# A change to a kernel

A Trainium2 kernel in raw Bass. Each change is traced through the code before it is run; then its result is given, and at the end why.

## The inputs

From the reference program:

~~~python
D_MODEL = 1024
BATCH = 1
SEQ = 1024
DEPTH = 1
CHUNK = 64
N_MEM = 256
EPS = 1e-6
GLA_HEADS = 4
GLA_DK = 64
GLA_DV = 128
GLA_WIDTH = GLA_HEADS * GLA_DV
GLA_KW = GLA_HEADS * GLA_DK
GATE_RANK = 16
GATE_TAU = 16.0
SG_WIDTH = D_MODEL - GLA_WIDTH
SG_GROUPS = 4
SG_GROUP_CH = SG_WIDTH // SG_GROUPS
SG_BLOCK = 128
X_HEADS = 4
X_HEAD_DIM = D_MODEL // X_HEADS
D_FF = -(-8 * D_MODEL // (3 * 256)) * 256
OFF_Q = 0
OFF_K = OFF_Q + GLA_KW
OFF_V = OFF_K + GLA_KW
OFF_G = OFF_V + GLA_WIDTH
OFF_A = OFF_G + GLA_WIDTH
OFF_U = OFF_A + GATE_RANK
OFF_SV = OFF_U + SG_WIDTH
D_IN = OFF_SV + SG_WIDTH
kernel_name = "hybrid_gla_gmlp_memxattn_sandwich"
_drawn_inputs = setup_inputs
def setup_inputs(seed: int = 0) -> dict:
    key = jax.random.key(seed)
    ks = jax.random.split(key, 24)
    L = DEPTH
    def w(k, shape, fan_in):
        return jax.random.normal(k, shape, jnp.float32) * (fan_in ** -0.5)
    def gain(k, shape):
        return 1.0 + 0.02 * jax.random.normal(k, shape, jnp.float32)
    def small(k, shape):
        return 0.02 * jax.random.normal(k, shape, jnp.float32)
    return {
        "x": jax.random.normal(ks[0], (BATCH, SEQ, D_MODEL), jnp.float32),
        "mem": jax.random.normal(ks[1], (BATCH, N_MEM, D_MODEL), jnp.float32),
        "norm_mix_pre": gain(ks[2], (L, D_MODEL)),
        "w_in": w(ks[3], (L, D_MODEL, D_IN), D_MODEL),
        "w_gate_up": w(ks[4], (L, GATE_RANK, GLA_KW), GATE_RANK),
        "b_gate": 0.5 + 0.1 * jax.random.normal(ks[5], (L, GLA_KW), jnp.float32),
        "gla_onorm": gain(ks[6], (L, GLA_WIDTH)),
        "sg_ln_g": gain(ks[7], (L, SG_WIDTH)),
        "sg_ln_b": small(ks[8], (L, SG_WIDTH)),
        "w_spatial": 0.5 * w(ks[9], (L, SG_GROUPS, SG_BLOCK, SG_BLOCK), SG_BLOCK),
        "b_spatial": gain(ks[10], (L, SG_GROUPS, SG_BLOCK)),
        "w_out": w(ks[11], (L, GLA_WIDTH + SG_WIDTH, D_MODEL), GLA_WIDTH + SG_WIDTH),
        "norm_mix_post": gain(ks[12], (L, D_MODEL)),
        "norm_x_pre": gain(ks[13], (L, D_MODEL)),
        "norm_mem": gain(ks[14], (L, D_MODEL)),
        "w_xq": w(ks[15], (L, D_MODEL, D_MODEL), D_MODEL),
        "w_xkv": w(ks[16], (L, D_MODEL, 2 * D_MODEL), D_MODEL),
        "w_xo": w(ks[17], (L, D_MODEL, D_MODEL), D_MODEL),
        "norm_x_post": gain(ks[18], (L, D_MODEL)),
        "norm_ffn_pre": gain(ks[19], (L, D_MODEL)),
        "w_ffn_gu": w(ks[20], (L, D_MODEL, 2 * D_FF), D_MODEL),
        "w_ffn_down": w(ks[21], (L, D_FF, D_MODEL), D_FF),
        "norm_ffn_post": gain(ks[22], (L, D_MODEL)),
    }
def setup_inputs(seed=0):
    import zlib
    import numpy as np
    out = dict(_drawn_inputs(seed))
    spreads = {}
    factors = {'gla_onorm': 5.458,
     'sg_ln_g': 8.0,
     'sg_ln_b': 8.0,
     'b_spatial': 5.197,
     'norm_mix_post': 3.613,
     'norm_x_pre': 4.205,
     'norm_mem': 2.992,
     'norm_x_post': 13.821,
     'norm_ffn_pre': 11.247,
     'norm_ffn_post': 22.961}
    for name, (base, spread) in spreads.items():
        noise = np.random.default_rng([zlib.crc32(name.encode()), seed]).standard_normal(out[name].shape)
        drawn = base * np.exp(spread * noise) if base else spread * noise
        out[name] = __import__('jax').numpy.asarray(drawn.astype(out[name].dtype))
    for name, factor in factors.items():
        out[name] = (out[name] * factor).astype(out[name].dtype)
    return out
~~~

## The kernel

This version passes the check below. Parts that the changes do not touch are left out, as marked.

~~~python
from contextlib import ExitStack
import concourse.bass as bass
from concourse import mybir
F32 = mybir.dt.float32
F32R = mybir.dt.float32r
ACT = mybir.ActivationFunctionType
ALU = mybir.AluOpType
AX = mybir.AxisListType
P = 128
EPS = 1e-6
CHUNK = 64
HEADS = 4
DK, DV = 64, 128
RANK = 16
GATE_TAU = 16.0
# ... lines 16 to 18 left out
def build(nc, x, x_t, mem, mem_t, w_in, w_a, w_gate_up, b_gate, sg_ln_g, sg_ln_b,
          w_spatial, w_out, norm_mix_post, w_xq, w_xkv,
          w_xo, norm_x_post, norm_ffn_pre, w_ffn_gu, w_ffn_down, norm_ffn_post, out):
    _, T, D = x.shape
    NM = mem.shape[1]
    KT, TT, MT = D // P, T // P, NM // P
    CW = 512
    GW = HEADS * DV
    KW = HEADS * DK
# ... lines 28 to 40 left out
    t_dram = [{name: nc.dram_tensor(f"block_{st}_{name}", [2, P, 2 * CW], F32, kind="Internal").ap()
# ... lines 42 to 86 left out
    STEPS = []
# ... lines 88 to 154 left out
        at = {("xq", 1): [("xq", 0, j) for j in (0, 2, 4, 6)],
              ("xv", 0): [("xq", 1, j) for j in (1, 2, 4, 5)]}.get((name, b))
# ... lines 157 to 186 left out
    with ctx:
        base = (nc.sbuf_base + 63) // 64 * 64
        K = 1024
        at = {}
# ... lines 191 to 197 left out
        def place(name, shape, dt, offset):
            return nc.alloc_sbuf_tensor_at(name, shape, dt, offset=offset)
        def little(name, shape, dt=F32):
            size = 4
            for s in shape[1:]:
                size *= s
            o = small[0]
            small[0] += (size + 31) // 32 * 32
            assert small[0] <= nc.sbuf_usable_end, small[0] - nc.sbuf_usable_end
            return place(name, shape, dt, o)
# ... lines 208 to 212 left out
        raw_act = place("raw_act", [P, KT, T], F32, at["act_hi"])
        memT_raw = place("memT_raw", [P, KT, NM], F32, at["act_hi"])
        xT_raw = place("xT_raw", [P, KT, T], F32, at["act_lo"])
# ... lines 216 to 220 left out
        wo_raw = place("wo_raw", [P, KT, CW], F32, at["w_lo"] + 16 * K)
        b_at = [(at["raw"], at["raw"] + 4 * K), (at["raw"] + 8 * K, at["gain"]),
                (at["w_lo"], at["w_lo"] + 4 * K), (at["w_lo"] + 8 * K, at["w_lo"] + 12 * K)]
# ... lines 224 to 226 left out
        s_at = {"s1": at["w_lo"] + 16 * K, "s2": at["w_hi"] + 16 * K, "s3": at["w_hi"]}
        s_hi = {n: place(n + "_hi", [P, 4, CW], F32R, o)[:, :, :] for n, o in s_at.items()}
        s_lo = {n: place(n + "_lo", [P, 4, CW], F32R, o + 8 * K)[:, :, :] for n, o in s_at.items()}
        s_raw = {n: place(n + "_raw", [P, 4, CW], F32, o + 8 * K)[:, :, :] for n, o in s_at.items()}
# ... lines 231 to 234 left out
        kv_lo = place("kv_lo", [P, 2 * KT, NM], F32R, at["resid"] + 16 * K)
        half = place("half", [P, TT, CW], F32, at["half"])
        memT_hi = place("memT_hi", [P, KT, NM], F32R, at["half"])
        memT_lo = place("memT_lo", [P, KT, NM], F32R, at["half"] + 8 * K)
# ... lines 239 to 245 stand in the diff
        stage = place("stage", [P, 3, CW], F32, at["gain"])
        stage_a = [place(f"stage_a{i}", [P, CW], F32, at["act_hi"] + (24 + 2 * i) * K) for i in range(3)]
        a_rows = place("a_rows", [P, 2, P], F32, at["spare"])
        stage_b = place("stage_b", [P, 3, CW], F32, at["half"] + 8 * K)
        wa_hi, wa_lo = (w[:, CNO[("qk", 0)] % 2, :, KW - RANK:KW] for w in (w_hi, w_lo))
        wsT = little("wsT", [P, HEADS, P])
        ident = little("ident", [P, P])
# ... lines 253 to 258 stand in the diff
        NVEC = sum(w for _, w in VECTORS)
        mem_first = place("mem_first", [P, NVEC + 4 * NM], F32, at["columns"])
        columns = mem_first[:, 0:NVEC]
        assert 4 * NVEC == at["act_hi"] - at["columns"]
# ... lines 263 to 270 left out
        mhalf = little("mhalf", [P, 4])
        ss = little("ss", [P, 2, 4])
        ssh = little("ssh", [P, TT])
        var = little("var", [P, 4])
        rstd = little("rstd", [P, 4, 4])
        mem_rstd, x_rstd, x_eps = little("mem_rstd", [P, MT]), little("x_rstd", [P, TT]), little("x_eps", [P, TT])
        bn = little("bn", [P, 6])
        mv = little("mv", [P, 2, 2])
        top = little("top", [P, 2, 2])
        den = little("den", [P, 2, 2])
        wraw = [[place("wraw0", [P, 2, CW], F32, at["raw"]), place("wraw1", [P, 2, CW], F32, at["raw"] + 4 * K)],
                [place("wraw2", [P, 2, CW], F32, at["resid"] + 16 * K), place("wraw3", [P, 2, CW], F32, at["tok"])]]
        gain_pre = place("gain_pre", [P, D], F32, at["raw"] + 8 * K)
        t2 = [place(f"t2_{i}", [P, CW], F32, at["gain"] + 2 * i * K) for i in range(2)]
# ... lines 285 to 355 left out
        def z_psum(t):
            return ps[:, (Z, O)[t % 2], 0:KW]
# ... lines 358 to 366 left out
        def sem(name):
            return ctx.enter_context(nc.semaphore(name))
        raw_landed = [sem(f"raw_landed{i}") for i in range(NRAW_DEEP)]
        gu_landed = [raw_landed[2 * i:2 * i + 2] for i in range(3)]
        small_landed, part_landed = sem("small_landed"), sem("part_landed")
# ... lines 372 to 375 left out
        consts = sem("consts")
# ... lines 377 to 381 left out
        ws_landed, ws_ready = sem("ws_landed"), sem("ws_ready")
        hi_split, lo_split = sem("hi_split"), sem("lo_split")
        squared, rstd_ready, xh_ready = sem("squared"), sem("rstd_ready"), sem("xh_ready")
        tr_done, tr_hi, tr_lo, tr_lower = sem("tr_done"), sem("tr_hi"), sem("tr_lo"), sem("tr_lower")
# ... lines 386 to 391 stand in the diff
        u_done, state_ready, o_done, gla_ready = (sem("u_done"), sem("state_ready"), sem("o_done"),
                                                  sem("gla_ready"))
        bn_ready, ln_ready, sg_done, mix_ready = sem("bn_ready"), sem("ln_ready"), sem("sg_done"), sem("mix_ready")
        b_landed, b_hi_done, b_lo_done = [sem(f"b_landed{i}") for i in range(4)], sem("b_hi_done"), sem("b_lo_done")
# ... lines 396 to 437 left out
        def bank(n, w=CW):
            return ps[:, n % MM_BANKS, 0:w]
# ... lines 440 to 498 left out
        def _(sp):
# ... lines 500 to 522 left out
            def block_in(q):
# ... lines 524 to 528 left out
                if name in ("p1", "p2", "p3"):
                    src = w_in[v + {"p1": 0, "p2": 2, "p3": 6}[name] + h]
                else:
                    t = {"p6": "t2", "p5": "t1", "p7": "t3", "p4": "t4"}[name]
                    sp.wait_ge(t_summed, 128 * st + {"t1": 48, "t2": 80, "t3": 96, "t4": 128}[t])
                    src = t_dram[st][t][h]
# ... lines 535 to 674 left out
        def _(pool):
            own = [0]
            def link(ins):
                own[0] += 1
                ins.then_inc(pool_own, 1)
                pool.wait_ge(pool_own, own[0])
# ... lines 681 to 684 left out
            pool.memset(wg[:, :], 0.0).then_inc(pool_own, 1)
            own[0] = 5
            pool.wait_ge(pool_own, 5)
            pool.affine_select(out=ident[:, :], in_=ident[:, :], compare_op=ALU.not_equal, fill=1.0,
                               base=0, pattern=[[-1, P]], channel_multiplier=1).then_inc(consts, 1)
            link(pool.affine_select(out=later[:, :], in_=later[:, :], compare_op=ALU.is_gt, fill=0.0,
                                    base=0, pattern=[[-1, P]], channel_multiplier=1))
            pool.memset(later[CHUNK:P, 0:CHUNK], 0.0).then_inc(consts, 1)
            pool.memset(inchunk[0:CHUNK, 0:1], 1.0).then_inc(consts, 1)
            pool.memset(inchunk[CHUNK:P, 1:2], 1.0).then_inc(consts, 1)
            pool.wait_ge(consts, 4)
            def rstd_of(job):
# ... lines 697 to 701 left out
                else:
                    pool.wait_ge(squared, squares(job))
                    s = squares(job) - 1
                    if kind == "gla":
                        n = 4
                        link(pool.tensor_scalar(var[:, 0:4], ss[:, s % 2, 0:4], x_eps[:, t:t + 1], None, ALU.add))
                    else:
# ... lines 709 to 713 left out
                        link(pool.tensor_scalar(var[:, 0:1], ss[:, s % 2, 0:1], other, EPS,
# ... lines 715 to 719 left out
                elif kind == "x":
                    dst = x_rstd[:, t:t + 1]
                    link(pool.tensor_scalar(x_eps[:, t:t + 1], var[:, 0:1], EPS, None, ALU.mult))
# ... lines 723 to 725 left out
            def store(n):
# ... lines 727 to 729 left out
                    pool.wait_ge(free_act, free_count(SNO["xo", b, r], "act"))
                else:
                    pool.wait_ge(free_dve, free_count(SNO["xq", b, r], "dve"))
                pool.dma_start((o_dram if o else s_dram)[4 * b + r // 2][:, r % 2 * CW:(r % 2 + 1) * CW],
# ... lines 734 to 740 stand in the diff
                return ap.rearrange("j p n -> p j n")
            def block_sum(st, r):
                t, v = t_dram[st], (4, 12)[st]
                b11, b21, b12, b22 = (w_in[v + o:v + o + 2] for o in (0, 2, 4, 6))
                dst, src, add = (("t1", b11, False), ("t3", b22, False), ("t1", b12, True), ("t2", t["t1"], False),
# ... lines 746 to 748 left out
                if add:
                    pool.dma_start(rows(t[dst]), rows(src), accum_op=ALU.add).then_inc(t_summed, 16)
                else:
                    pool.dma_start(rows(t[dst]), rows(src)).then_inc(t_summed, 16)
            for n in range(len(STEPS)):
                if n == X_SUMMED:
                    for no in range(9):
# ... lines 756 to 762 stand in the diff
                for t in X_SQUARE.get(n, ()):
                    rstd_of(("x", t))
                if n in at_step:
                    store(at_step[n])
            pool.wait_ge(squared, squares(("x", 7)))
            pool.memset(state[:, 1, 1, :, :], 0.0).then_inc(consts, 1)
            pool.wait_ge(consts, 7)
# ... lines 770 to 777 left out
            pool.tensor_tensor(out=s_raw["s3"], in0=s_raw["s3"], in1=s_tmp["s3"],
                               op=ALU.subtract).then_inc(s3_made, 1)
# ... lines 780 to 794 left out
            for i in range(FT):
# ... lines 796 to 818 left out
                pool.tensor_tensor(out=s2b, in0=p5, in1=r11, op=ALU.subtract).then_inc(pool_sums, 1)
# ... lines 820 to 822 left out
                pool.tensor_tensor(out=s4b, in0=u2, in1=s2b, op=ALU.subtract).then_inc(pool_sums, 1)
# ... lines 824 to 833 left out
        def _(act):
            own = [0]
            def link(ins):
                own[0] += 1
                ins.then_inc(act_own, 1)
                act.wait_ge(act_own, own[0])
# ... lines 840 to 856 left out
            def in_square(g):
# ... lines 858 to 860 left out
                if kind == "mem" or t + 2 < TT:
                    u = t if kind == "mem" else t + 2
                    act.dma_start(tok[:, t % 2, :], xd[u]).then_inc(tok_landed[t % 2], 16)
            def tr_evac(g):
# ... lines 865 to 869 left out
                if g[0] == "xn3":
# ... lines 871 to 874 left out
                    if t < 4:
                        act.wait_ge(x_back[t], 32)
                        halves = ps[:, b0:b0 + 2, :].rearrange("p b (k n) -> p k b n", k=KT)
                        nc.scalar.activation(resid[:, t, :].rearrange("p (k b n) -> p k b n", k=KT, b=2), halves,
                                             ACT.Copy).then_inc(x_raw, 1)
                        nc.scalar.activation(act_hi[:, :, cols].rearrange("p k (b n) -> p k b n", b=2), halves,
                                             ACT.Copy).then_inc(tr_hi, 2)
                    else:
                        act.wait_ge(x_back[t], 32)
                        nc.scalar.activation(resid[:, t, 0:CW].rearrange("p (a n) -> p a n", a=4), both[:, 0:4, :],
                                             ACT.Copy).then_inc(tr_hi, 1)
# ... lines 886 to 888 left out
                        nc.scalar.activation(act_hi[:, 4:8, cols], both[:, 4:8, :], ACT.Copy).then_inc(tr_hi, 1)
                    return
                for b in range(2):
                    nc.scalar.activation(tr_target(g, b, True), tr_bank(g, b), ACT.Copy).then_inc(tr_hi, 1)
# ... lines 893 to 896 left out
            def gate(t):
                act.wait_ge(z_read, t + 1)
                zt = resid[:, t, 0:KW]
# ... lines 900 to 902 left out
            def evac(n):
                kind, b, t = STEPS[n]
                if kind in ("xk", "xv"):
                    act.wait_ge(mm_done, n + 1)
                    f = 4 * b + t + (KT if kind == "xv" else 0)
                    nc.scalar.activation(kv_hi[:, f, :], bank(n, NM), ACT.Copy).then_inc(kv_hi_done, 1)
                elif kind == "xo":
# ... lines 910 to 915 left out
                    nc.scalar.activation(stage_of(m), bank(n), ACT.Copy,
                                         scale=mem_rstd[:, t % MT:t % MT + 1]).then_inc(free_act, 1)
                elif kind == "k":
                    act.wait_ge(mm_done, n + 1)
                    if t == 0:
                        act.wait_ge(consts, 6)
# ... lines 922 to 929 stand in the diff
                        gate(t - 2)
                elif kind in ("vg", "su"):
                    block_evac(n, int(kind == "su"), BLOCKS[b], t)
                elif kind in ("wo", "o"):
                    act.wait_ge(mm_done, n + 1)
                    if b == 0:
                        act.wait_ge(xx_act, 24)
                        m = y_first(kind, t)
                        nc.scalar.activation(JUNK, bank(n), ACT.Square, scale=D ** -0.5,
                                             accum_out=ssh[:, t:t + 1]).then_inc(y_squared, 1)
                        act.wait_ge(y_squared, m)
                    else:
                        square((kind + "_y", t), [bank(n)])
                elif kind == "s":
                    act.wait_ge(top_ready, 8 * b + t + 1)
                    dst = half[:, t, :] if b == 0 else tok[:, t % 2, 0:CW]
                    if b == 1 and t >= 2:
                        act.wait_ge(tr_done, TRNO["probs", t - 2] + 1)
                    for h in range(2):
                        ins = nc.scalar.activation(dst[:, h * NM:(h + 1) * NM], bank(n)[:, h * NM:(h + 1) * NM],
                                                   ACT.Exp, bias=top[:, t % 2, h:h + 1], scale=XD ** -0.5,
# ... lines 951 to 955 left out
            def block_evac(n, st, name, i):
                lo, up = x_rstd[:, i:i + 1], x_rstd[:, 4 + i:5 + i]
# ... lines 958 to 961 left out
                if name == "p1":
# ... lines 963 to 967 left out
                    nc.scalar.activation(half[:, i, :], ps[:, i, :], ACT.Copy, scale=lo).then_inc(xx_act, 1)
                    if st == 0 and i < 2:
                        gate(TT - 2 + i)
                elif name == "p6":
                    act.wait_ge(gla_ready if st else kdec_ready, i + 1)
                    nc.scalar.activation(resid[:, i, cs], ps[:, i, :], ACT.Copy, scale=lo).then_inc(xx_act, 1)
                elif name == "p5":
                    act.wait_ge(gla_ready if st else kdec_ready, 5 + i)
                    nc.scalar.activation(resid[:, 4 + i, cs], rolling(i), ACT.Copy, scale=up).then_inc(rl_act, 1)
                else:
                    if st:
                        act.wait_ge(u_done, 5 + i)
                    nc.scalar.activation(half[:, 4 + i, :], ps[:, i, :], ACT.Gelu_apprx_tanh if st else ACT.Copy,
                                         scale=up).then_inc(xx_act, 1)
            def block_finish(st, name, i):
# ... lines 983 to 991 left out
                elif name == "p7":
                    act.wait_ge(xx_dve, 4 * st + i + 1)
                    v = resid[:, 4 + i, cs]
                    nc.scalar.activation(v, v, ACT.Gelu_apprx_tanh if st else ACT.Silu, scale=-1.0).then_inc(
                        u_ready if st else g_ready, 1)
            def suffix(t):
                act.wait_ge(suf_done, t + 1)
                b = suf_psum(t)
                nc.scalar.activation(resid[:, t, KW:2 * KW], ps[:, b, 0:KW], ACT.Exp,
                                     scale=1.0 / GATE_TAU).then_inc(act_own, 1)
                nc.scalar.activation(decay[:, t, :], ps[:, b, KW:KW + 4], ACT.Exp,
                                     scale=1.0 / GATE_TAU).then_inc(suf_read, 1)
                own[0] += 1
            def readout(t):
# ... lines 1006 to 1010 left out
                nc.scalar.activation(resid[:, t, CW:D].rearrange("p (a b n) -> p b a n", a=2, b=2),
                                     ps[:, U:O + 1, 2 * P:2 * P + 2 * DV].rearrange("p b (a n) -> p b a n", a=2),
                                     ACT.Copy).then_inc(o_read, 1)
                act.wait_ge(o_read, t + 1)
                square(("gla", t), [o_row(t, h) for h in range(HEADS)], spare[:, :])
            def block_split(q):
# ... lines 1017 to 1023 left out
                nc.scalar.activation(b_hi[q % 4][:, :, :], b_raw[q % 4][:, :, :], ACT.Copy).then_inc(b_hi_done, 1)
            def s1_scale():
                act.wait_ge(xt_landed[0], 48)
                for k in range(4):
                    v = s_tmp["s1"][:, k, :]
                    nc.scalar.activation(v, v, ACT.Copy, scale=pre["mix"][:, 4 + k:5 + k]).then_inc(s1_scaled, 1)
            def s_split(name):
                if name == "s3":
                    act.wait_ge(s3_made, 1)
                    for k in range(4):
                        nc.scalar.activation(s_hi[name][:, k, :], s_raw[name][:, k, :], ACT.Copy,
                                             scale=pre["mix"][:, k:k + 1]).then_inc(s_hi_done, 1)
                    return
                act.wait_ge(s_made, 4 * S_NO[name] + 4)
                nc.scalar.activation(s_hi[name], s_raw[name], ACT.Copy).then_inc(s_hi_done, 1)
# ... lines 1039 to 1041 left out
            def ring_in(n):
# ... lines 1043 to 1051 left out
                nc.scalar.activation(w_hi[:, 1, n % RING, :], b_of(kind, i), ACT.Copy).then_inc(ring_hi, 1)
            def pair_in(n):
# ... lines 1054 to 1061 left out
                nc.scalar.activation(pair_at(m, True), pairs[n % 4], ACT.Copy).then_inc(ring_hi, 2)
            def sum1_in(t):
                act.wait_ge(s1_sum, t - 3)
                act.wait_ge(resid_ready, TT + (4 if t < 7 else 8))
                nc.scalar.activation(sums12_hi[:, t - 4, 0:4, :], resid[:, t, 0:CW].rearrange("p (a n) -> p a n", a=4),
                                     ACT.Copy).then_inc(s1_hi, 1)
            def sum2_in(t):
                act.wait_ge(s2_sum, t - 3)
                nc.scalar.activation(sums12_hi[:, t - 4, 4:8, :], resid[:, t, CW:D].rearrange("p (a n) -> p a n", a=4),
                                     ACT.Copy).then_inc(s2_hi, 1)
# ... lines 1072 to 1110 left out
            def xt_split(k):
# ... lines 1112 to 1119 left out
                nc.scalar.activation(act_hi[:, k, :], xT_raw[:, k, :], ACT.Copy,
                                     scale=pre["mix"][:, k:k + 1]).then_inc(xt_hi, 1)
            nc.scalar.preload_act_table_set("natural_log_exp_and_others")
            for h in range(2):
                act.wait_ge(mem_landed[h], 16)
                for k in ((0, 1), (4, 5, 6, 7))[h]:
                    nc.scalar.activation(memT_hi[:, k, :], mem_raw(k), ACT.Copy,
                                         scale=pre["mem"][:, k:k + 1]).then_inc(mem_hi, 1)
# ... lines 1128 to 1228 left out
        def _(dve):
            own = [0]
            def link(ins):
                own[0] += 1
                ins.then_inc(dve_own, 1)
                dve.wait_ge(dve_own, own[0])
            def xh(g):
# ... lines 1236 to 1239 left out
                src = resid[:, t, :]
# ... lines 1241 to 1244 left out
                if kind == "xn3":
                    dve.wait_ge(gains_landed, 80)
                    nc.vector.scalar_tensor_tensor(out=tok[:, t % 2, :], in0=src, scalar=r, in1=gain_pre[:, :],
                                                   op0=ALU.mult, op1=ALU.mult).then_inc(xh_ready, 1)
                    return
                nc.vector.tensor_scalar(tok[:, t % 2, :], src, r, None, ALU.mult).then_inc(xh_ready, 1)
            def tr_evac(g):
                n = TRNO[g]
                if g[0] == "xn3":
# ... lines 1254 to 1257 left out
                    if t < 4:
                        dve.wait_ge(tr_hi, 2 * n + 2)
                        hi, lo = (w[:, :, cols].rearrange("p k (b n) -> p k b n", b=2) for w in (act_hi, act_lo))
                        nc.vector.tensor_tensor(lo, ps[:, b0:b0 + 2, :].rearrange("p b (k n) -> p k b n", k=KT),
                                                hi.bitcast(F32), ALU.subtract).then_inc(tr_lo, 2)
# ... lines 1263 to 1270 left out
                    nc.vector.tensor_tensor(a[:, 0:4, :], a[:, 0:4, :], both[:, 0:4, :],
                                            ALU.subtract).then_inc(dve_own, 1)
# ... lines 1273 to 1278 left out
                    nc.vector.tensor_tensor(b[:, 4:8, :], both[:, 4:8, :], a[:, 0:4, :],
                                            ALU.subtract).then_inc(s2_sum, 1)
# ... lines 1281 to 1284 left out
                    nc.vector.tensor_tensor(act_lo[:, 4:8, cols], both[:, 4:8, :],
                                            act_hi[:, 4:8, cols].bitcast(F32), ALU.subtract).then_inc(tr_lo, 2)
                    dve.wait_ge(s2_sum, t - 3)
                    nc.vector.tensor_tensor(a[:, 4:8, :], a[:, 4:8, :], b[:, 4:8, :],
                                            ALU.subtract).then_inc(s4_sum, 1)
                    return
                for b in range(2):
                    dve.wait_ge(tr_hi, 2 * n + b + 1)
                    nc.vector.tensor_tensor(tr_target(g, b, False), tr_bank(g, b),
                                            tr_target(g, b, True).bitcast(F32), ALU.subtract).then_inc(tr_lo, 1)
# ... lines 1295 to 1312 left out
            def gate_rows(t):
# ... lines 1314 to 1316 left out
                nc.vector.tensor_copy(aT[:, t * P:(t + 1) * P], a_psum(t)).then_inc(a_ready, 1)
            def gate(t):
                dve.wait_ge(z_done, t + 1)
                zm, za = resid[:, t, KW:2 * KW], resid[:, t, 0:KW]
                link(nc.vector.tensor_scalar(zm, z_psum(t), 0.0, None, ALU.min))
                nc.vector.scalar_tensor_tensor(out=za, in0=zm, scalar=2.0, in1=z_psum(t),
                                               op0=ALU.mult, op1=ALU.subtract).then_inc(z_read, 1)
                dve.wait_ge(gate_l, t + 1)
                nc.vector.tensor_tensor(za, zm, za, ALU.subtract).then_inc(loga_ready, 1)
            def evac(n):
                kind, b, t = STEPS[n]
                if kind in ("xk", "xv"):
                    f = 4 * b + t + (KT if kind == "xv" else 0)
                    dve.wait_ge(kv_hi_done, f + 1)
                    nc.vector.tensor_tensor(kv_lo[:, f, :], bank(n, NM), kv_hi[:, f, :].bitcast(F32),
                                            ALU.subtract).then_inc(free_dve, 1)
                elif kind == "xq":
# ... lines 1334 to 1338 left out
                    nc.vector.tensor_tensor(stage_of(m), bank(n), mem_rows, ALU.mult).then_inc(free_dve, 1)
                elif kind == "q":
                    pair, hf = 1 - t // 2, t % 2
                    dve.wait_ge(mm_done, n + 1)
                    o = CW + KW + pair * P
                    nc.vector.tensor_scalar(resid[:, 4 * hf:4 * hf + 4, o:o + P],
# ... lines 1345 to 1350 stand in the diff
                        gate(t - 2)
                elif kind in ("vg", "su"):
                    block_add(n, int(kind == "su"), BLOCKS[b], t)
                    if kind == "vg" and b == 0 and t < 2:
# ... lines 1355 to 1357 left out
                elif kind in ("wo", "o"):
# ... lines 1359 to 1369 left out
                    if b == 0:
                        nc.vector.tensor_tensor(dst, bank(n), gain[:, 0:CW], ALU.mult).then_inc(free_dve, 1)
                    else:
                        nc.vector.tensor_tensor(spare[:, :], bank(n), gain[:, CW:D], ALU.mult).then_inc(free_dve, 1)
                        dve.wait_ge(free_dve, free_count(n, "dve"))
                        return lambda: residual(kind, t)
                elif kind == "s":
# ... lines 1377 to 1381 left out
                    nc.vector.tensor_scalar(top[:, t % 2, :], top[:, t % 2, :], -(XD ** -0.5), None,
                                            ALU.mult).then_inc(top_ready, 1)
# ... lines 1384 to 1397 left out
            def block_add(n, st, name, i):
# ... lines 1399 to 1403 left out
                if name == "p2":
                    dve.wait_ge(xx_act, 12 * st + i + 1)
                    v = half[:, i, :]
                    nc.vector.scalar_tensor_tensor(out=v, in0=rolling(i), scalar=lo, in1=v,
                                                   op0=ALU.mult, op1=ALU.add).then_inc(rl_dve, 1)
                    return
                if name == "p7":
                    dve.wait_ge(rl_act, 4 * st + i + 1)
                    v = resid[:, 4 + i, cs]
                    nc.vector.scalar_tensor_tensor(out=v, in0=ps[:, i, :], scalar=up, in1=v,
                                                   op0=ALU.mult, op1=ALU.subtract).then_inc(xx_dve, 1)
                    return
                v = resid[:, i, cs]
                if name == "p5":
                    dve.wait_ge(rl_act, 4 * st + i + 1)
                    dve.wait_ge(xx_act, 12 * st + 4 + i + 1)
                    nc.vector.scalar_tensor_tensor(out=v, in0=rolling(i), scalar=lo, in1=v,
                                                   op0=ALU.mult, op1=ALU.subtract).then_inc(rl_dve, 1)
                    return
                dve.wait_ge(rl_dve, 12 * st + 4 + i + 1)
                nc.vector.scalar_tensor_tensor(out=v, in0=rolling(i), scalar=lo, in1=v,
                                               op0=ALU.mult, op1=ALU.add).then_inc(rl_dve, 1)
            def decayed_keys(t):
# ... lines 1427 to 1429 left out
                nc.vector.tensor_tensor(kk, kk, resid[:, t, KW:2 * KW], ALU.mult).then_inc(kdec_ready, 1)
# ... lines 1431 to 1473 left out
            def block_split(q):
                dve.wait_ge(b_hi_done, q + 1)
                nc.vector.tensor_tensor(b_lo[q % 4][:, :, :], b_raw[q % 4][:, :, :], b_hi[q % 4][:, :, :].bitcast(F32),
                                        ALU.subtract).then_inc(b_lo_done, 1)
# ... lines 1478 to 1531 left out
            def pair_out(n):
                m = ORDER[n]
                dve.wait_ge(ring_hi, NPROD + 2 * n + 2)
                nc.vector.tensor_tensor(pair_at(m, False), pairs[n % 4], pair_at(m, True).bitcast(F32),
                                        ALU.subtract).then_inc(ring_lo, 2)
            def sum1_out(t):
                up = slice(t * P, (t + 1) * P)
                dve.wait_ge(s1_hi, t - 3)
                nc.vector.tensor_tensor(act_hi[:, 0:4, up], resid[:, t, 0:CW].rearrange("p (a n) -> p a n", a=4),
                                        sums12_hi[:, t - 4, 0:4, :].bitcast(F32), ALU.subtract).then_inc(s1_ready, 1)
            def sum2_out(t):
                up = slice(t * P, (t + 1) * P)
                dve.wait_ge(s2_hi, t - 3)
                nc.vector.tensor_tensor(act_lo[:, 0:4, up], resid[:, t, CW:D].rearrange("p (a n) -> p a n", a=4),
                                        sums12_hi[:, t - 4, 4:8, :].bitcast(F32), ALU.subtract).then_inc(s2_ready, 1)
            def sum34_out(t):
# ... lines 1548 to 1550 left out
                nc.vector.tensor_tensor(sums34_lo[:, :, cols], resid[:, j, :].rearrange("p (a n) -> p a n", a=8),
                                        sums34_hi[:, :, cols].bitcast(F32), ALU.subtract).then_inc(s34_ready, 1)
            def gu_sum1(i):
                for h in range(2):
                    dve.wait_ge(gu_landed[gu_set(i)][h], gu_count(i, h))
                nc.vector.tensor_tensor(gate_up(i, 2), gate_up(i, 0), gate_up(i, 2),
                                        ALU.subtract).then_inc(t_done[i % 2], 1)
            def gu_sum3(i):
                nc.vector.tensor_tensor(gate_up(i, 0), gate_up(i, 1), gate_up(i, 0),
                                        ALU.subtract).then_inc(t_done[i % 2], 1)
            def gu_sum2(i):
                dve.wait_ge(t_done[i % 2], 4 * (i // 2) + 1)
                nc.vector.tensor_tensor(t2[i % 2][:, :], gate_up(i, 1), gate_up(i, 2), ALU.subtract).then_inc(t_done[i % 2], 1)
            def gu_sum4(i):
                dve.wait_ge(t_done[i % 2], 4 * (i // 2) + 3)
                nc.vector.tensor_tensor(gate_up(i, 3), gate_up(i, 3), t2[i % 2][:, :], ALU.subtract).then_inc(t_done[i % 2], 1)
            def gu_add(n):
# ... lines 1568 to 1572 left out
                elif kind == "p3":
# ... lines 1574 to 1579 left out
                    nc.vector.tensor_tensor(u, u, p1b[i % 2], ALU.mult).then_inc(h0_done, 1)
# ... lines 1581 to 1584 left out
                elif kind == "p4":
                    dve.wait_ge(up1_done, i + 1)
                    dve.wait_ge(silu1_done, i + 1)
                    nc.vector.tensor_tensor(p5b[i % 3], p5b[i % 3], g1b[i % 2], ALU.mult).then_inc(h1_done, 1)
            def wd_sum(k, s):
                if s == 0:
                    dve.wait_ge(wd_landed, 32 * (k + 1))
                    nc.vector.tensor_tensor(wd[0], wd[1], wd[0], ALU.subtract).then_inc(wd_summed, 1)
                    nc.vector.tensor_tensor(wd[1], wd[3], wd[1], ALU.subtract).then_inc(wd_summed, 1)
                    return
                dve.wait_ge(wd_summed, 4 * k + 2)
                nc.vector.tensor_tensor(wd[3], wd[3], wd[0], ALU.subtract).then_inc(wd_summed, 1)
                dve.wait_ge(wd_summed, 4 * k + 3)
                nc.vector.tensor_tensor(wd[2], wd[2], wd[3], ALU.subtract).then_inc(wd_summed, 1)
# ... lines 1599 to 1605 left out
            def xt_split(k):
                dve.wait_ge(xt_hi, XT_NO[k] + 1)
                nc.vector.scalar_tensor_tensor(out=act_lo[:, k, :], in0=xT_raw[:, k, :],
                                               scalar=pre["mix"][:, k:k + 1], in1=act_hi[:, k, :].bitcast(F32),
                                               op0=ALU.mult, op1=ALU.subtract).then_inc(xt_lo, 1)
            dve.wait_ge(mem_landed[0], 16)
            for k in (2, 3):
                nc.vector.tensor_scalar(memT_hi[:, k, :], mem_raw(k), pre["mem"][:, k:k + 1], None,
                                        ALU.mult).then_inc(mem_hi_dve, 1)
            for h in range(2):
                dve.wait_ge(mem_landed[h], 16)
                for k in range(4 * h, 4 * h + 4):
                    wait_mem_hi(dve, k)
                    nc.vector.scalar_tensor_tensor(out=memT_lo[:, k, :], in0=mem_raw(k),
                                                   scalar=pre["mem"][:, k:k + 1], in1=memT_hi[:, k, :].bitcast(F32),
                                                   op0=ALU.mult, op1=ALU.subtract).then_inc(mem_lo, 1)
# ... lines 1622 to 1624 left out
            for n in range(len(STEPS)):
# ... lines 1626 to 1664 left out
                if n == 5:
                    dve.wait_ge(consts, 1)
                    dve.wait_ge(rstd_ready, JNO["mem", 1] + 1)
                    for t in range(MT):
                        nc.vector.tensor_scalar(mem_cols[:, t, :], ident[:, :], 0.0, mem_rstd[:, t:t + 1],
                                                ALU.mult, ALU.add).then_inc(mem_cols_ready, 1)
# ... lines 1671 to 1673 left out
                        nc.vector.tensor_copy(mem_rows[:, h * NM:(h + 1) * NM],
                                              ps[:, TR, 0:NM]).then_inc(mem_rows_ready, 1)
                if STEPS[n] == ("xo", 1, 7):
                    dve.wait_ge(ws_landed, 16)
# ... lines 1678 to 1683 stand in the diff
                    link(nc.vector.tensor_copy(wa_hi, raw_a[:, :, :]))
                    nc.vector.tensor_tensor(wa_lo, raw_a[:, :, :], wa_hi.bitcast(F32),
                                            ALU.subtract).then_inc(wa_ready, 1)
                if then:
# ... lines 1688 to 1732 left out
            def final(t):
# ... lines 1734 to 1740 left out
                if h == 0:
                    nc.vector.tensor_tensor(two, two, gain_post[:, CW:D], ALU.mult).then_inc(scaled_done, 1)
                nc.vector.tensor_tensor(dst, one, gain_post[:, 0:CW], ALU.mult).then_inc(scaled_done, 1)
# ... lines 1744 to 1746 left out
                for part, src in ((1, two), (0, dst)) if h else ((0, dst), (1, two)):
                    dve.wait_ge(scaled_done, 2 * t + 2 if h == 0 else t + 9 - part)
                    cs = slice(part * CW, (part + 1) * CW)
                    nc.vector.scalar_tensor_tensor(out=resid[:, t, cs], in0=src, scalar=r, in1=resid[:, t, cs],
                                                   op0=ALU.mult, op1=ALU.add).then_inc(final_ready, 1)
# ... lines 1752 to 1761 left out
            for t in range(TT):
                if t == 4:
                    for u in range(4):
                        c = c22[u // 2][:, u % 2, :]
                        dve.wait_ge(c22_squared, u + 1)
                        nc.vector.tensor_tensor(c, c, gain_post[:, CW:D], ALU.mult).then_inc(scaled_done, 1)
                final(t)
        @block.tensor
        def _(pe):
# ... lines 1771 to 1775 left out
            def transposes(g):
# ... lines 1777 to 1793 left out
                for j, s in enumerate(tr_source(g)):
# ... lines 1795 to 1799 left out
                    for b in range(2):
                        rows = slice(b * CHUNK, (b + 1) * CHUNK)
                        ins = nc.tensor.transpose(ps[:, bank0 + b, j * CHUNK:(j + 1) * CHUNK], s[rows, :],
                                                  ident[rows, rows])
                ins.then_inc(tr_done, 1)
            def linear(n, t, w=CW, off=0):
                c = chunk_of(STEPS[n])
                s = c % 2
                for k in range(KT):
                    if n == FIRST[c] and k % 2 == 0:
                        pe.wait_ge(lo_split, splits(4 * c + k // 2))
                    ks = slice(t * P, (t + 1) * P)
                    ins = three(bank(n, w), (act_hi[:, k, ks], act_lo[:, k, ks]),
                                (w_hi[:, s, k, off:off + w], w_lo[:, s, k, off:off + w]), k == 0, k == KT - 1)
                    if n == len(STEPS) - 1 and k == 3:
# ... lines 1815 to 1830 stand in the diff
                nc.tensor.matmul(ps[:, O, 0:P], ident[:, :], ident[:, :], start=True, stop=True)
            def first_keys(n, t):
                fs = slice(t * P, (t + 1) * P)
                dst = bank(n, NM)
# ... lines 1835 to 1951 left out
            for n, (kind, b, t) in enumerate(STEPS):
# ... lines 1953 to 1987 left out
                elif kind == "xq":
# ... lines 1989 to 1993 left out
                    for h in range(2):
                        for f in range(2):
                            fo = 2 * h + f
                            ins = three(bank(n)[:, h * NM:(h + 1) * NM],
# ... lines 1998 to 2000 left out
                elif kind == "xo":
# ... lines 2002 to 2004 left out
                    for f in range(2):
# ... lines 2006 to 2008 left out
                        ins = three(bank(n), tuple(v[:, KT + k, m * P:(m + 1) * P] for v in (kv_hi, kv_lo)),
                                    (w_hi[:, s, k, :], w_lo[:, s, k, :]), f == 0, f == 1)
                    ins.then_inc(mm_done, 1)
                elif kind == "q":
# ... lines 2013 to 2015 left out
                    for k in range(KT):
                        if t == 0 and k % 2 == 0:
                            pe.wait_ge(lo_split, splits(4 * c + k // 2))
                        qs, ts = slice(pair * P, (pair + 1) * P), slice(hf * CW, (hf + 1) * CW)
                        ins = three(bank(n), (w_hi[:, s, k, qs], w_lo[:, s, k, qs]),
                                    (act_hi[:, k, ts], act_lo[:, k, ts]), k == 0, k == KT - 1)
# ... lines 2022 to 2028 stand in the diff
                    if t >= 2:
                        gate(t - 2)
                else:
                    first = {"wo": "mix", "s": "xn2", "o": "probs"}.get(kind)
# ... lines 2033 to 2157 left out
~~~

## The check

Each version is built for the chip and then run in the instruction-level simulator with its race detector on. The run must end, and the outputs must be finite and agree with the reference within bounds. A version can fail by a data race, a semaphore race, a deadlock, NaN or inf, wrong values, a read of memory that it has not written, or a refusal by the build. The simulator fills memory that was never written with NaN and refuses most reads of bytes that still belong to an earlier tile.

## Change 1, to the kernel above

~~~diff
--- before.py
+++ after.py
@@ -239,7 +239,7 @@
         raw_a = place("raw_a", [P, KT, RANK], F32, at["half"])
         tok = place("tok", [P, 2, D], F32, at["tok"])
         state = place("state", [P, 2, 2, 2, P], F32, at["tok"])
-        aT = place("aT", [P, T], F32, at["tok"] + 4 * K)
+        aT = place("aT", [P, T], F32R, at["tok"] + 4 * K)
         gain = place("gain", [P, D], F32, at["gain"])
         gain_ln = place("gain_ln", [P, D], F32, at["tok"] + 4 * K)
         spare = place("spare", [P, CW], F32, at["spare"])
@@ -253,6 +253,7 @@
         later = little("later", [P, P])
         inchunk = little("inchunk", [P, 2])
         wg = little("wg", [P, KW])
+        wg_parts = little("wg_parts", [P, KW], F32R)
         decay = little("decay", [P, TT, 4])
         mix_neg = little("mix_neg", [P, 4])
         VECTORS = [("mem", KT), ("mix", KT), ("x", KT), ("gla", HEADS), ("bsp", HEADS)]
@@ -386,6 +387,7 @@
         mm_done, free_act, free_dve = sem("mm_done"), sem("free_act"), sem("free_dve")
         kv_hi_done, wa_ready = sem("kv_hi_done"), sem("wa_ready")
         a_read, a_turned, a_ready = sem("a_read"), sem("a_turned"), sem("a_ready")
+        a_lo = sem("a_lo")
         z_done, z_read, gate_e, gate_l, loga_ready = (sem("z_done"), sem("z_read"), sem("gate_e"),
                                                       sem("gate_l"), sem("loga_ready"))
         suf_done, suf_read, kdec_ready = sem("suf_done"), sem("suf_read"), sem("kdec_ready")
@@ -734,7 +736,8 @@
                                stage_of(n)).then_inc(stored[stage_no(n)], 16)
             rstd_of(("mem", 0))
             rstd_of(("mem", 1))
-            for r, src in ((0, w_gate_up[0]), (CHUNK, b_gate[0:1, :])):
+            for r, src in ((0, w_gate_up[0]), (RANK, w_gate_up[0]), (2 * RANK, w_gate_up[0]),
+                           (2 * 32, b_gate[0:1, :]), (3 * 32, b_gate[0:1, :])):
                 pool.dma_start(wg[r:r + src.shape[0], :], src).then_inc(small_landed, 16)
             at_step = {SNO["xo" if n >= 16 else "xq", n % 16 // 8, n % 8]: n for n in range(32)}
             def rows(ap):
@@ -756,7 +759,8 @@
                         pool.wait_ge(stored[no], 16 * stage_uses(no, 32))
                     pool.memset(a_rows[:, :, :], 0.0).then_inc(consts, 1)
                     pool.wait_ge(consts, 5)
-                    pool.memset(a_rows[:, :, CHUNK:CHUNK + 1], 1.0).then_inc(consts, 1)
+                    pool.memset(a_rows[:, :, CHUNK:].rearrange("p g (j r) -> p g j r", j=2)[:, :, :, 0:1],
+                                1.0).then_inc(consts, 1)
                     pool.wait_ge(consts, 6)
                     block_sum(0, 0)
                     block_sum(0, 1)
@@ -922,8 +926,10 @@
                     act.wait_ge(rstd_ready, JNO["x", t] + 1)
                     if t >= 2:
                         act.wait_ge(a_turned, t - 1)
-                    nc.scalar.activation(a_rows[:, t % 2, 0:RANK], bank(n, RANK), ACT.Copy,
-                                         scale=x_rstd[:, t:t + 1]).then_inc(a_read, 1)
+                    for c in (1, 0, 2):
+                        part = a_rows[:, t % 2, c * RANK:(c + 1) * RANK]
+                        nc.scalar.activation(part if c == 1 else part.bitcast(F32R), bank(n, RANK), ACT.Copy,
+                                             scale=x_rstd[:, t:t + 1]).then_inc(a_read, 1)
                     nc.scalar.activation(resid[:, t, CW:CW + KW], bank(n)[:, RANK:RANK + KW],
                                          ACT.Copy, scale=x_rstd[:, t:t + 1]).then_inc(free_act, 1)
                     if t >= 2:
@@ -1345,6 +1351,10 @@
                                             bank(n).rearrange("p (t n) -> p t n", t=4), DK ** -0.5, None,
                                             ALU.mult).then_inc(free_dve, 1)
                 elif kind == "k":
+                    dve.wait_ge(a_read, 3 * t + 2)
+                    nc.vector.tensor_tensor(a_rows[:, t % 2, RANK:2 * RANK].bitcast(F32R),
+                                            a_rows[:, t % 2, RANK:2 * RANK], a_rows[:, t % 2, 0:RANK],
+                                            ALU.subtract).then_inc(a_lo, 1)
                     if t:
                         gate_rows(t - 1)
                     if t >= 2:
@@ -1678,6 +1688,12 @@
                     nc.vector.memset(wsT[CHUNK:P, :, 0:CHUNK], 0.0).then_inc(ws_ready, 1)
                 if STEPS[n] == ("q", 0, 0):
                     link(nc.vector.tensor_scalar(mix_neg[:, :], pre["mix"][:, 0:4], -1.0, None, ALU.mult))
+                if STEPS[n] == ("q", 0, 1):
+                    dve.wait_ge(small_landed, 16 * 5)
+                    link(nc.vector.tensor_copy(wg_parts[:, :], wg[:, :]))
+                    for r in (slice(32, 64), slice(96, P)):
+                        nc.vector.tensor_tensor(wg_parts[r, :], wg[r, :], wg_parts[r, :].bitcast(F32),
+                                                ALU.subtract).then_inc(wa_ready, 1)
                 if STEPS[n] == ("q", 0, 2):
                     dve.wait_ge(part_landed, 16)
                     dve.wait_ge(mm_done, SNO["q", 0, 1] + 1)
@@ -1815,16 +1831,16 @@
                         transposes(("xn3", 6))
                 ins.then_inc(mm_done, 1)
             def turn_gate(t):
-                pe.wait_ge(a_read, t + 1)
+                pe.wait_ge(a_read, 3 * t + 3)
+                pe.wait_ge(a_lo, t + 1)
                 nc.tensor.transpose(a_psum(t), a_rows[:, t % 2, :], ident[:, :]).then_inc(a_turned, 1)
             def gate(t):
                 if t == 0:
-                    pe.wait_ge(small_landed, 16 * 2)
                     pe.wait_ge(consts, 7)
                 elif t >= 2:
                     pe.wait_ge(z_read, t - 1)
                 pe.wait_ge(a_ready, t + 1)
-                nc.tensor.matmul(z_psum(t), aT[:, t * P:(t + 1) * P], wg[:, :],
+                nc.tensor.matmul(z_psum(t), aT[:, t * P:(t + 1) * P], wg_parts[:, :],
                                  start=True, stop=True).then_inc(z_done, 1)
             pe.wait_ge(consts, 1)
             for _ in range(WARM):
@@ -2022,7 +2038,7 @@
                     ins.then_inc(mm_done, 1)
                 elif kind == "k":
                     if t == 0:
-                        pe.wait_ge(wa_ready, 1)
+                        pe.wait_ge(wa_ready, 3)
                     linear(n, t, RANK + KW, KW - RANK)
                     if t:
                         turn_gate(t - 1)
~~~

### Trace

1. The hunks, in order.
- `aT` changes from F32 to F32R, same bytes at `at["tok"] + 4 * K`.
- New `wg_parts` [P, KW] F32R, 1024 bytes per partition from `little`.
- New semaphore `a_lo`.
- Pool issues five DMAs into `wg` instead of two, to rows 0-15, 16-31, 32-47, 64 and 96, all on `small_landed`.
- The memset of ones in `a_rows` covers columns 64 and 96; still one increment of `consts`.
- ScalarE writes three 16-column copies into `a_rows`, in the order c = 1, 0, 2, each incrementing `a_read`.
- VectorE subtracts in place in `a_rows` columns 16-31, incrementing `a_lo`.
- VectorE fills `wg_parts` at step `("q", 0, 1)`, with two increments of `wa_ready`.
- `turn_gate` waits `a_read >= 3t+3` and `a_lo >= t+1`; `gate` loses its `small_landed` wait and reads `wg_parts`.
- The PE wait at `k`, t = 0 becomes `wa_ready >= 3`.

2. Does the layout give the right product? After the transpose, rows 0-15 of `aT` are a_hi (c = 0), rows 16-31 are a_lo (c = 1 after the subtract), rows 32-47 are a_hi (c = 2), and rows 64 and 96 are ones. `wg_parts` rows 0-31 hold w_hi twice. Rows 32-47 hold `wg - wg_parts` = w_lo, and rows 48-63 hold 0 - 0. Row 64 is b_hi, row 96 is b_lo, and the rest are zero from `pool.memset(wg[:, :], 0.0)`. The sum is a_hi·w_hi + a_lo·w_hi + a_hi·w_lo + b_hi + b_lo; only lo·lo is dropped. The memset view is `a_rows[:, :, 64:]`, 64 columns split as j = 2, r = 32, taking r = 0: columns 64 and 96, which match the bias rows `2 * 32` and `3 * 32`.

3. `small_landed`. Five DMAs of 16 give 80, and the only printed wait is `dve.wait_ge(small_landed, 16 * 5)`. The old constant `16 * 2` matched two DMAs. A wait for the full total cannot be met by partial completions. The five destinations are disjoint rows. The `wg` memset is ordered before them by `pool.wait_ge(pool_own, 5)`. The DVE read of the zero rows follows the DMAs, which follow that wait. No cast is involved, since `wg` stays F32.

4. The removed wait in `gate`. PE no longer reads `wg`. It reads `wg_parts` first at `gate(0)`, in step k, t = 2, behind `pe.wait_ge(wa_ready, 3)` at t = 0. `wa_ready` gets two increments at `("q", 0, 1)` and one at `("q", 0, 2)`, total 3, so the wait needs all of them. The copy is ordered before both subtracts by `link`. The subtracts write rows 32-63 and 96-127, disjoint, and both SBUF inputs of each start on the same partition, so the quadrant hang of the Trainium skill's "VectorE: DVE Perf Modes" does not arise. Every row of `wg_parts` is written by the copy before any read.

5. `a_read` and `a_lo` counts. All `a_read` increments come from ScalarE, in queue order.
- t = 0: DVE waits for 2 (c = 1 and c = 0 done), PE waits for 3 and `a_lo >= 1`.
- t = 3: DVE waits for 11, PE for 12 and 4.
- t = 7: DVE waits for 23, PE for 24 and 8; ScalarE reaches 24 and DVE reaches 8.
The DVE subtract touches columns 0-31, while the c = 2 copy writes columns 32-47, so the two can overlap harmlessly.

6. Reuse of slot `t % 2`. ScalarE at t ≥ 2 waits `a_turned >= t - 1`, the transpose of tile t-2. That transpose waited `a_lo >= t - 1`, so the DVE access to the slot is finished before ScalarE overwrites it. At t = 0, `act.wait_ge(consts, 6)` covers both memsets, and the `consts` count is unchanged at 5 then 6. The bank release `free_act` stays on the last ScalarE read; DVE does not read that bank.

7. Can the new DVE wait close a cycle? DVE at step t waits for ScalarE's copies of t. Those need `mm_done` of step t, `rstd_ready` and `a_turned >= t-1`. PE runs `linear(t)`, then `turn_gate(t-1)`, then `gate(t-2)`. `turn_gate(t-1)` needs `a_lo >= t`, given at the start of DVE step t-1. `gate(t-2)` needs `a_ready >= t-1`, from `gate_rows(t-2)` in DVE step t-1, which needs `turn_gate(t-2)` from PE step t-1. ScalarE's `gate(t-2)` waits `z_read >= t-1`, given in DVE step t after the subtract, and it stands after the copies of t in ScalarE's queue. Each wait points to an earlier position, and the last tile's `a_lo` arrives in step 7. The waits at the head of `gate_rows` and the call of `turn_gate(7)` are left out.

8. Operand legality. The transpose reads `a_rows` and `ident` as F32, as before, and copies the 4-byte values. `gate_rows` writes `aT` by `tensor_copy` under its F32R type, so the matmul operand is produced as F32R; values of a_hi, a_lo, ones and zeros are already representable. `wg_parts` is written as F32R by the copy and the subtracts and read back through `.bitcast(F32)`, which reinterprets the same 4 bytes. Both matmul operands are F32R, 128 rows by 128 and by 256 columns, and `z_psum(t)` is 256 fp32 in one bank with `start=True`. The new form is an F32 tile written through `.bitcast(F32R)` by ScalarE and VectorE. The element size stays 4 bytes and alignment holds; whether the build accepts mixed views of one tile, the Trainium skill does not say, so this stays open.

9. Rounding. If the F32R write rounds, a_lo carries the remainder. If it does not, a_lo and w_lo are zero. The first reading gives the product within the dropped lo·lo term.

10. Space. `little` grows by 1024 bytes and asserts against `nc.sbuf_usable_end`. The lines that set `small[0]` are left out, so the total cannot be formed. The semaphore count grows by one; the full list is also left out.

11. Weighing. No printed line shows a race, a miscount or a cycle. The open points are both at build time: the `little` assert and the F32R views of `a_rows`, neither decided by printed lines. The riskiest new access is the in-place DVE subtract on `a_rows` between ScalarE's writes and PE's transpose. It is closed by `dve.wait_ge(a_read, 3 * t + 2)` before it, `pe.wait_ge(a_lo, t + 1)` after it, and `act.wait_ge(a_turned, t - 1)` for reuse. The forecast is a pass, with a build refusal as the most likely alternative.

Verdict before the run: it passes the check (chance of passing: 66 in 100).

### Result

The version passed the check. It also gave the right result on a Trainium2 chip.

## Why change 1 passed

A near version read memory that it had not written, or went out of bounds:

~~~text
RuntimeError: Attempt to read data for sbuf tensor a_rows_98 (id: 55) accessed memory that's potentially conflicting with
  - a_parts_99 (line 199, 
~~~

From that version to this one (the hunks that bear on the fault; 4 others are left out):

~~~diff
--- before.py
+++ after.py
@@ -247,5 +247,4 @@
         stage_a = [place(f"stage_a{i}", [P, CW], F32, at["act_hi"] + (24 + 2 * i) * K) for i in range(3)]
         a_rows = place("a_rows", [P, 2, P], F32, at["spare"])
-        a_parts = place("a_parts", [P, 2, P], F32R, at["spare"])
         stage_b = place("stage_b", [P, 3, CW], F32, at["half"] + 8 * K)
         wa_hi, wa_lo = (w[:, CNO[("qk", 0)] % 2, :, KW - RANK:KW] for w in (w_hi, w_lo))
@@ -928,6 +927,7 @@
                     if t >= 2:
                         act.wait_ge(a_turned, t - 1)
-                    for c in (0, 2 * RANK):
-                        nc.scalar.activation(a_parts[:, t % 2, c:c + RANK], bank(n, RANK), ACT.Copy,
+                    for c in (1, 0, 2):
+                        part = a_rows[:, t % 2, c * RANK:(c + 1) * RANK]
+                        nc.scalar.activation(part if c == 1 else part.bitcast(F32R), bank(n, RANK), ACT.Copy,
                                              scale=x_rstd[:, t:t + 1]).then_inc(a_read, 1)
                     nc.scalar.activation(resid[:, t, CW:CW + KW], bank(n)[:, RANK:RANK + KW],
@@ -1352,8 +1352,8 @@
                                             ALU.mult).then_inc(free_dve, 1)
                 elif kind == "k":
-                    dve.wait_ge(a_read, 2 * t + 1)
-                    nc.vector.scalar_tensor_tensor(out=a_parts[:, t % 2, RANK:2 * RANK], in0=bank(n, RANK),
-                                                   scalar=x_rstd[:, t:t + 1], in1=a_rows[:, t % 2, 0:RANK],
-                                                   op0=ALU.mult, op1=ALU.subtract).then_inc(a_lo, 1)
+                    dve.wait_ge(a_read, 3 * t + 2)
+                    nc.vector.tensor_tensor(a_rows[:, t % 2, RANK:2 * RANK].bitcast(F32R),
+                                            a_rows[:, t % 2, RANK:2 * RANK], a_rows[:, t % 2, 0:RANK],
+                                            ALU.subtract).then_inc(a_lo, 1)
                     if t:
                         gate_rows(t - 1)
~~~

The change could most easily have broken in the split of the gate rows in `a_rows`. Columns 0-47 are written as F32R and then read as F32 by the transpose; columns 0-15 are also read as F32 by VectorE. This version keeps one tile and changes only the view: `part.bitcast(F32R)` on ScalarE, `a_rows[:, t % 2, RANK:2 * RANK].bitcast(F32R)` on VectorE. Every byte read as `a_rows` was last written as `a_rows`, ordered by `dve.wait_ge(a_read, 3 * t + 2)`, `pe.wait_ge(a_read, 3 * t + 3)` and `pe.wait_ge(a_lo, t + 1)`.

The near version placed a second tile, `a_parts`, at the same `at["spare"]`, wrote through it and read through `a_rows`. The rule comes from the message and the check's statement: most reads of bytes that belong to another tile are refused, here `a_rows_98` against `a_parts_99`. The message names no instruction; the reader is likely the VectorE op with `in1=a_rows[:, t % 2, 0:RANK]`. The transpose's lines in that version are not printed. `a_rows` also shares bytes with `spare` in the passing kernel, where `pool.memset(a_rows[:, :, :], 0.0)` first writes it whole under its own name.

That VectorE op also read `bank(n, RANK)` after `a_read >= 2 * t + 1`, while ScalarE had two more reads of the bank to go. The Trainium skill's "PSUM — Partial Sum Buffer" calls two engines on one bank and quadrant at the same time a collision; the message does not report one, so whether it would have occurred is not shown. Here only ScalarE reads it.

The trace in hindsight. Steps 5 and 6 give the order that the pass needs: the counts 2/3/1, 11/12/4 and 23/24/8 recount correctly, and `a_turned >= t - 1` guards slot reuse. The result settles both doubts of step 11: the build accepts the F32R views of `a_rows` (step 8), and the 1024 bytes of `wg_parts` and the extra semaphore fit (step 10). Step 8 treated the views as a possible build refusal and did not note that they keep writes and reads under one tile name. Steps 3 (other `small_landed` users), 4 ("PE no longer reads `wg`"), 7 (`gate_rows` waits, `turn_gate(7)`) and 10 rested on left-out lines.

To carry over. When a change needs the same SBUF bytes as both F32 and F32R, check that every read uses the tile name under which those bytes were last written: a `.bitcast` view of one tile passed, and a read under one name of bytes last written through a second tile at the same offset was refused by the simulator.
